# A change to a kernel

A Trainium2 kernel in raw Bass. Each change is traced through the code before it is run; then its result is given, and at the end why.

## The inputs

From the reference program:

~~~python
D_MODEL = 1024
BATCH = 1
SEQ = 1024
DEPTH = 1
DEC_BATCH = 8
DEC_SEQ = 4
PAST_LEN = 8192
PAGE_SIZE = 128
D_MIX = D_MODEL
D_CONV = D_MIX // 2
D_LRU = D_MIX - D_CONV
CONV_GROUPS = 8
LRU_HEADS = 8
LRU_HEAD_DIM = D_LRU // LRU_HEADS
CONV_WIDTH = 31
LRU_CONV_WIDTH = 4
LRU_C = 8.0
D_FF = 2816
D_PLE = 256
D_IN = 2 * D_CONV + 2 * D_LRU
EPS = 1e-6
FFN_RES_WEIGHT = 0.5
kernel_name = "hymba_conformer_rglru_macaron_step"
~~~

The reference program's inputs, by name, type and shape:

~~~text
x_prompt: float32 [1, 1024, 1024]
x_sample: float32 [8, 4, 1024]
cache_conv: float32 [1, 8, 30, 512]
state_lru_conv: float32 [1, 8, 3, 512]
state_lru_h: float32 [1, 8, 512]
p_prompt: float32 [1, 1, 1024, 256]
p_sample: float32 [1, 8, 4, 256]
ffn1_pre_g: float32 [1, 1024]
ffn1_post_g: float32 [1, 1024]
ffn1_w_gu: float32 [1, 1024, 5632]
ffn1_w_down: float32 [1, 2816, 1024]
mix_pre_g: float32 [1, 1024]
mix_post_g: float32 [1, 1024]
w_in: float32 [1, 1024, 2048]
conv_w: float32 [1, 31, 512]
conv_b: float32 [1, 512]
conv_norm_g: float32 [1, 512]
lru_conv_w: float32 [1, 4, 512]
lru_conv_b: float32 [1, 512]
lru_wa: float32 [1, 8, 64, 64]
lru_ba: float32 [1, 512]
lru_wx: float32 [1, 8, 64, 64]
lru_bx: float32 [1, 512]
lru_lambda: float32 [1, 512]
w_out: float32 [1, 1024, 1024]
ffn2_pre_g: float32 [1, 1024]
ffn2_post_g: float32 [1, 1024]
ffn2_w_gu: float32 [1, 1024, 5632]
ffn2_w_down: float32 [1, 2816, 1024]
ple_norm_g: float32 [1, 1024]
ple_w_gate: float32 [1, 1024, 1024]
ple_w_proj: float32 [1, 256, 1024]
ple_post_g: float32 [1, 1024]
~~~

## The kernel

This version passes the check below. Parts that the changes do not touch are left out, as marked.

~~~python
from contextlib import ExitStack
import concourse.bass as bass
from concourse import mybir
F32 = mybir.dt.float32
F32R = mybir.dt.float32r
ALU = mybir.AluOpType
ACT = mybir.ActivationFunctionType
P = 128
D = 1024
KT = D // P
FF = 2816
NJ = 4
PLE = 256
PT = PLE // P
SEQ, NB, DEC = 1024, 8, 4
TOK = SEQ + NB * DEC
NC = 3
C = TOK // NC
LAST = SEQ - 2 * C
CW, LW = 31, 4
CH, LH = CW - 1, LW - 1
BLK = 32
NBLK = 2 * NB + 1 + SEQ // BLK
NOUT = NBLK - 1
CG = 8
CSLOT = BLK // CG
EPS = 1e-6
G = 2
NI = FF // P // G
WIDE = 256
HALF = KT * WIDE // 2
PAIRS = KT // 2
SQ = 3
BANKS = 6
# ... lines 35 to 43 left out
OUT_UNITS = ((0, 1, 2, 3), (2, 3, 4, 5), (4, 5, 6, 7))
def out_tiles(c):
    return [2 * (n % 4) + t for n in OUT_UNITS[c] for t in range(2)]
PLE_SEQ = [(c, n) for c in range(NC) for n in OUT_UNITS[c]]
def ring_plan():
    at, n = {}, 0
    def put(*key):
        nonlocal n
        at[key if len(key) > 1 else key[0]] = n
        n += 1
    def put_ple(c, v, ts):
        for t in ts:
            put("ple", c, v % 4, t)
# ... lines 57 to 84 left out
    for c in range(NC):
        for m in out_tiles(c):
            put("wout", c, m)
    at["ffn", 1] = n
    n += NI * STEP
    for u in PLE_SEQ[:2]:
        put_ple(*u, (0, 1))
    for c in range(NC):
        for k in range(PT):
# ... lines 94 to 109 stand in the diff
         + [("conv", c, NJ) for c in range(NC)]
         + [(n, c, KT) for c in range(NC) for n in ("post2", "pre3")]
         + [(n, c, KT) for c in range(NC) for n in ("post3", "pre4")]
         + [("post4", c, KT) for c in range(NC)])
NORM = {(n, c): i for i, (n, c, _) in enumerate(NORMS)}
TILES = [t for _, _, t in NORMS]
BEHIND = [i for i, (n, _, _) in enumerate(NORMS) if not n.startswith("pre")]
SQ0 = [sum(TILES[:i]) for i in range(len(TILES) + 1)]
ADD0 = [sum(t - 1 for t in TILES[:i]) for i in range(len(TILES) + 1)]
CHAIN = list(range(len(NORMS)))
CHAIN[NORM["pre3", 0]], CHAIN[NORM["post2", 1]] = NORM["post2", 1], NORM["pre3", 0]
POS = {i: n for n, i in enumerate(CHAIN)}
PAIR_SLOTS = ((0, 1), (2, 3, 4), (5, 6, 7), (8, 9, 10), (11, 12, 13), (14, 15))
def aux_plan():
    at, n = {}, 0
# ... lines 125 to 132 stand in the diff
        for t in slots:
            at["conv", t] = n
            n += 1
# ... lines 136 to 139 left out
    for i in CHAIN[first:]:
        norm(i)
    return at
RING, RING_N = ring_plan()
AUX = aux_plan()
WIDE0 = {"ffn1": 0, "mix": 2 * NI, "ffn2": 2 * NI + 16, "ple": 4 * NI + 16}
N_WIDE = WIDE0["ple"] + 8
# ... lines 147 to 169 left out
def cols(c):
    return slice(C * c, C * c + C)
def build(nc, a, out):
    ctx = ExitStack()
    with ctx:
        base = (nc.sbuf_base + 63) // 64 * 64
        at = [base]
        def place(name, shape, dt=F32, offset=None):
            size = 4
            for s in shape[1:]:
                size *= s
            if offset is None:
                offset = at[0]
                at[0] += (size + 31) // 32 * 32
            t = nc.alloc_sbuf_tensor_at(name, [P] + list(shape[1:]), dt, offset=offset)
            return t, offset, offset + (size + 31) // 32 * 32
        def tile(name, shape, dt=F32):
            return place(name, shape, dt)[0]
        x_hi = tile("x_hi", [P, KT, TOK], F32R)
        x_lo = tile("x_lo", [P, KT, TOK], F32R)
        w_hi = [tile(f"w_hi{s}", [P, KT * WIDE], F32R) for s in range(2)]
        w_lo = [tile(f"w_lo{s}", [P, KT * WIDE], F32R) for s in range(2)]
        raw = tile("raw", [P, KT * WIDE])
        rstd_pre = tile("rstd_pre", [P, TOK])
        rstd_post, norm_at, _ = place("rstd_post", [P, 2, C])
# ... lines 195 to 201 stand in the diff
        eps_t = tile("eps_t", [P, 1])
        sp = tile("sp", [P, 8, NJ])
        st_out = tile("st_out", [P, NJ, 36])
        pool0 = at[0]
        acc = tile("acc", [P, KT, TOK])
        a_hi = tile("a_hi", [P, G, TOK], F32R)
        a_lo = tile("a_lo", [P, G, TOK], F32R)
        wd_hi, wd_at, _ = place("wd_hi", [P, G * D], F32R)
        wd_lo = tile("wd_lo", [P, G * D], F32R)
        tmp_g, tmp_at, _ = place("tmp_g", [P, 2, C])
# ... lines 212 to 214 left out
        rawd, rawd_at, _ = place("rawd", [P, G * D])
        ffn_end = at[0]
        x_in = place("x_in", [P, 3 * NC - 1, D], offset=pool0)[0]
        x_in8 = place("x_in8", [P, 1, D], offset=wd_at + 4096)[0]
# ... lines 219 to 225 stand in the diff
        row = 4 * TOK
        gt_size = 4 * NBLK * BLK
        gt_last, _, e = place("gt_last", [P, NBLK, BLK], offset=g_at)
        gsrc = [place(f"gsrc{b}", [P, SEQ + NB * BLK], offset=g_at + gt_size * b)[0] for b in range(2)]
        conv_mid = place("conv_mid", [P, TOK], offset=g_at + gt_size)[0]
        even_at = g_at + gt_size + 4 * (SEQ + NB * BLK)
        gt_even, _, mix_end = place("gt_even", [P, NBLK, BLK], offset=even_at)
        gt_odd, _, eo = place("gt_odd", [P, NBLK, BLK], offset=yl_at + 6 * row)
        assert eo <= g_at
        assert max(ffn_end, mix_end) <= nc.sbuf_usable_end, (ffn_end, mix_end, nc.sbuf_usable_end)
        zt, _, e = place("zt", [P, SEQ // BLK + NB, BLK], offset=norm_at)
        assert e <= sq_at
        zs = place("zs", [P, NB, BLK], offset=sq_at)[0]
        rev, _, e = place("rev", [P, NJ, 4 * BLK], offset=norm_at)
# ... lines 240 to 242 left out
        hs = place("hs", [P, NJ, TOK], offset=yl_at + 4 * row)[0]
        gate_raw = place("gate_raw", [P, 2, NJ, P], offset=yl_at + 2 * row)[0]
        ux_p, _, e = place("ux_p", [P, 2, LH + C], offset=yh_at)
        ux_s, _, e = place("ux_s", [P, 2, NB, LH + DEC], offset=e)
        lru_q = place("lru_q", [P, 2, C], offset=e)[0]
        xc_hi, _, e = place("xc_hi", [P, 2, C], F32R, offset=e)
        lru_a = place("lru_a", [P, 2, C], offset=e)[0]
        xc_lo, _, e = place("xc_lo", [P, 2, C], F32R, offset=e)
        gw_hi, _, e = place("gw_hi", [P, 2, NJ, P], F32R, offset=e)
        gw_lo, _, e = place("gw_lo", [P, 2, NJ, P], F32R, offset=e)
        xc, _, e = place("xc", [P, 2, C], offset=e)
        lru_r, _, e = place("lru_r", [P, 2, C], offset=e)
        lru_i, _, e = place("lru_i", [P, 2, C], offset=e)
        toep_first, _, e = place("toep_first", [P, CG, 2, P], offset=e)
        assert e <= yl_at
        glu = place("glu", [P, 2, C], offset=yl_at + 4 * row)[0]
        oc, _, e = place("oc", [P, KT, C], offset=g_at)
        st_stage, _, e = place("st_stage", [P, NJ * P], offset=e)
        ge, _, e = place("ge", [P, 2, C], offset=e)
        assert e <= mix_end
        toep_dram = nc.dram_tensor("toeplitz", (NJ * P, 2, BLK, BLK), F32, kind="Internal").ap()
        ps = ctx.enter_context(nc.psum_tensor("ps", [P, BANKS, 512], F32))
        ps_aux = ctx.enter_context(nc.psum_tensor("ps_aux", [P, 2, 512], F32))
        def f32(t):
            return t.bitcast(F32)
        def oc_tile(c, m, n=1):
            return oc[:, m:m + n, :] if c == 0 else acc[:, m:m + n, cols(c - 1)]
        def acc_tile(c, m, n=1):
# ... lines 271 to 276 stand in the diff
                return rstd_pre[:, cols(c)]
            return rstd_post[:, BEHIND.index(i) % 2, :]
        def vec(name, k):
            return params[:, ROW[name] + k:ROW[name] + k + 1]
# ... lines 281 to 288 left out
        def sem(name):
            return ctx.enter_context(nc.semaphore(name))
# ... lines 291 to 293 left out
        psum_full = sem("psum_full")
        psum_free = sem("psum_free")
# ... lines 296 to 299 left out
        wide_lo = sem("wide_lo")
# ... lines 301 to 310 left out
        root_done = sem("root_done")
        spread_out = sem("spread_out")
# ... lines 313 to 348 left out
        conv_out = [sem(f"conv_out{j}") for j in range(NJ)]
        states_out = sem("states_out")
        p_read = sem("p_read")
# ... lines 352 to 358 stand in the diff
        down_src = [a[f"ffn{f}_w_down"][0].rearrange("(i t p) n -> i p t n", t=G, p=P)
                    for f in (1, 2)]
        win_src = a["w_in"][0].rearrange("(k p) (u n) -> u p k n", p=P, n=WIDE)
# ... lines 362 to 399 left out
        def load_x(eng, c):
            for q in range(3):
                n, r0 = (P, C * c + P * q) if q < 2 else (C - 2 * P, C * c + 2 * P)
# ... lines 403 to 409 left out
        def load_rows(eng, half):
# ... lines 411 to 420 left out
            eng.dma_start(st_rows[NB * LH:NB * LH + NB, :], a["state_lru_h"][0]).then_inc(rows_in, 16)
# ... lines 422 to 426 left out
        def inverse(i):
            b = 4 * (POS[i] % 2)
            return std[:, b:b + 3]
        @block.sync
        def _(sp_eng):
            eng = sp_eng
            def load_wide(v, src=None):
                src = wide_src(v) if src is None else src
                for h in range(2):
                    if not isinstance(v, int) or v > 0:
                        eng.wait_ge(wide_lo, v * 2 + (h - 1))
# ... lines 438 to 444 left out
            def ffn_loads(f):
# ... lines 446 to 450 left out
                    load_down(i + d0, down_src[f][i])
                    load_wide(i * 2 + (v0 + 2), gu_src[f][0, i + 1])
                    load_wide(i * 2 + (v0 + 3), gu_src[f][1, i + 1])
# ... lines 454 to 469 stand in the diff
            load_x(eng, 2)
            load_wide(1)
            ffn_loads(0)
# ... lines 473 to 487 left out
            for g, name in enumerate(("lru_wa", "lru_wx")):
                w = a[name][0].rearrange("(j two) r n -> two r j n", two=2)
                for half in range(2):
                    eng.dma_start(gate_raw[64 * half:64 * half + 64, g, :, 64 * half:64 * half + 64],
                                  w[half]).then_inc(gate_in, 16)
# ... lines 493 to 502 left out
            for dst, r in ((out["lconv_p"][0, 0], 0),
                           (out["lconv_s"][0].rearrange("b w n -> (b w) n"), LH),
                           (out["h_p"][0], LH + NB * LH), (out["h_s"][0], LH + NB * LH + 1)):
                eng.dma_start(dst, st_stage[r:r + dst.shape[0], :]).then_inc(states_out, 16)
# ... lines 507 to 510 left out
            eng.wait_ge(x_lo_done, 3 * PAIRS + PAIRS)
# ... lines 512 to 514 left out
            for c in range(NC):
                for q in range(3):
                    n, r0 = (P, C * c + P * q) if q < 2 else (C - 2 * P, C * c + 2 * P)
                    if c == 2 and q == 2:
                        n = LAST - 2 * P
                        eng.dma_start(p_in[n:n + NB * DEC, 8, :],
                                      a["p_sample"][0].rearrange("b t n -> (b t) n")
                                      ).then_inc(p_read, 16)
                    eng.dma_start(p_in[0:n, 3 * c + q, :], a["p_prompt"][0, 0, r0:r0 + n, :]
# ... lines 524 to 533 stand in the diff
        @block.gpsimd
        def _(eng):
            eng.memset(ident[:, :], 0.0).then_inc(const_ready, 1)
            eng.memset(ones[:, 0:1], 1.0 / (P * KT)).then_inc(const_ready, 1)
            eng.memset(ones[:, 1:2], 1.0 / (P * NJ)).then_inc(const_ready, 1)
            eng.memset(eps_t[:, :], EPS).then_inc(const_ready, 1)
            eng.memset(std[:, 12:15], -0.5).then_inc(const_ready, 1)
            eng.wait_ge(const_ready, 5)
            eng.affine_select(out=ident[:, :], in_=ident[:, :], compare_op=ALU.not_equal, fill=1.0,
                              base=0, pattern=[[-1, P]], channel_multiplier=1
                              ).then_inc(const_ready, 1)
            def load_cache(j):
                for q in range(4):
                    n0 = P * j + BLK * q
                    eng.dma_start(gt(j)[BLK * q + 2:BLK * q + BLK, 0:2 * NB:2, :],
                                  a["cache_conv"][0, :, :, n0:n0 + BLK].rearrange("b w n -> w b n")
                                  ).then_inc(cache_in[j % 2], 16)
            def store_states(j):
                eng.wait_ge(gt_done, 2 * j + 2)
                eng.wait_ge(cache_in[j % 2], 64 * (j // 2 + 1))
                for q in range(4):
                    r0, n0 = BLK * q, P * j + BLK * q
                    eng.dma_start(out["conv_p"][0, 0, :, n0:n0 + BLK],
                                  gt(j)[r0 + 2:r0 + BLK, NBLK - 1, :]).then_inc(conv_out[j], 16)
# ... lines 558 to 560 left out
                    eng.dma_start(out["conv_s"][0, :, CH - DEC:CH, n0:n0 + BLK].rearrange(
                        "b w n -> w b n"), gt(j)[r0:r0 + DEC, 1:2 * NB:2, :]).then_inc(conv_out[j], 16)
            def zero_blocks(j, n):
                eng.memset(gt(j)[:, 0:2 * NB, :], 0.0).then_inc(gt_zero, 1)
                eng.memset(gt(j)[:, 2 * NB, :], 0.0).then_inc(gt_zero, 1)
                eng.wait_ge(gt_zero, 2 * n + 2)
                load_cache(j)
            def inverse_root(name, c):
                i = NORM[name, c]
                if POS[i] > 1:
                    eng.wait_ge(aux_full, AUX["spread", CHAIN[POS[i] - 2]] + 1)
                eng.wait_ge(mean_done, POS[i] + 1)
                eng.tensor_tensor(inverse(i), std[:, 8:11], std[:, 12:15], ALU.pow
                                  ).then_inc(root_done, 1)
# ... lines 575 to 579 left out
            eng.wait_ge(psum_full, RING["ffn", 0] + NI * STEP)
# ... lines 581 to 585 left out
            eng.wait_ge(x_lo_done, 3 * PAIRS)
            eng.wait_ge(sq_done, SQ0[NORM["pre2", 2] + 1])
# ... lines 588 to 602 left out
        def _(eng):
            def bank(n, ncols=C):
                if n >= BANKS:
                    eng.wait_ge(psum_free, n - BANKS + 1)
                return ps[:, n % BANKS, 0:ncols]
            def bank_at(base_n, off):
                eng.wait_ge(psum_free, base_n + (off - BANKS + 1))
# ... lines 610 to 616 left out
            def tile_product(dst, s, t, c, mid=None, xs=(x_hi, x_lo)):
                for k in range(KT):
                    wh, wl = wide(s, k, t)
                    mm = passes(dst, wh, wl, xs[0][:, k, cols(c)], xs[1][:, k, cols(c)],
                                k == 0, k == KT - 1)
                    if k == KT - 1:
                        mm.then_inc(psum_full, 1)
                    if mid:
                        mid(k)
            def start_products(c, ts, mid=None):
                dsts = [bank(RING["first", c, t]) for t in ts]
                for k in range(KT):
                    if c == 0 and k % 4 == 0 and ts[0] != 3:
                        eng.wait_ge(wide_lo, ts[0] + k // 4 + 1)
                    eng.wait_ge(psum_free, RING["xT", c, k] + 1)
                    for dst, t in zip(dsts, ts):
                        wh, wl = wide(t // 2, k, t % 2)
                        mm = passes(dst, wh, wl, x_hi[:, k, cols(c)], x_lo[:, k, cols(c)],
                                    k == 0, k == KT - 1)
                        if k == KT - 1:
                            mm.then_inc(psum_full, 1)
                    if mid:
                        mid(k)
            def norm_sum(name, c):
                i = NORM[name, c]
                n = AUX["norm", i]
                eng.wait_ge(add_done, ADD0[i + 1])
                if i == FIRST:
# ... lines 645 to 650 stand in the diff
                    mm = eng.matmul(ps_aux[:, n % 2, q:q + 1], ssum[:, i % 2, t0:t0 + P],
                                    scale, start=True, stop=True)
                mm.then_inc(aux_full, 1)
            def norm_spread(name, c):
                i = NORM[name, c]
                n = AUX["spread", i]
                eng.wait_ge(root_done, POS[i] + 1)
                if i == FIRST:
                    eng.wait_ge(aux_free, LAST_GATED)
                elif i > 0:
                    eng.wait_ge(spread_out, POS[i])
                for q in range(3):
                    w = min(P, C - P * q)
                    mm = eng.matmul(ps_aux[:, n % 2, P * q:P * q + w],
                                    inverse(i)[:, q:q + 1].broadcast_to([P, P]), ident[:, P - w:P],
                                    start=True, stop=True)
                mm.then_inc(aux_full, 1)
            def down_products(f, i, c, ms=range(KT), mid=None):
                Q = NI * NC * G * f
                eng.wait_ge(a_lo_done, i * (NC * G) + (Q + 2 * c + 2))
                for m in ms:
                    off = down_tile(f, i, c, m)
                    bank_at(i * STEP, off)
                    dst = ps[:, off % BANKS, 0:C]
                    for t in range(G):
                        sl = slice(t * D + m * P, t * D + m * P + P)
                        mm = passes(dst, wd_hi[:, sl], wd_lo[:, sl], a_hi[:, t, cols(c)],
                                    a_lo[:, t, cols(c)], t == 0, t == G - 1)
                    mm.then_inc(psum_full, 1)
# ... lines 680 to 690 left out
            def wide_ready(f, i, s):
                eng.wait_ge(wide_lo, i * 4 + (2 * WIDE0[f"ffn{f + 1}"] + 2 * (s + 1)))
# ... lines 693 to 700 left out
            def ffn_first(f, x0, mid):
                for c in range(NC):
                    eng.wait_ge(x_lo_done, x0 + PAIRS * (c + 1))
# ... lines 704 to 734 left out
            def to_features(src, n, c, k):
                dst = bank(n)
                for q in range(3):
                    w = min(P, C - P * q)
                    mm = eng.transpose(dst[:, P * q:P * q + w],
                                       src(3 * c + q)[0:w, k * P:k * P + P], ident[0:w, 0:w])
                mm.then_inc(psum_full, 1)
# ... lines 742 to 749 left out
            dst = bank(RING["params"], 512)
# ... lines 751 to 753 left out
            for j in range(NJ):
                mm = eng.transpose(dst[:, 2 * P + 32 * j:2 * P + 32 * j + 32],
                                   st_rows[0:32, j * P:j * P + P], ident[0:32, 0:32])
            mm.then_inc(psum_full, 1)
# ... lines 758 to 780 left out
            def vg_group(c, ns, mid=None):
                dsts = [bank(RING["vg", c, n]) for n in ns]
                for k in range(KT):
                    if k % 2 == 0:
                        eng.wait_ge(x_lo_done, PAIRS * c + k // 2 + 1)
                    for dst, n in zip(dsts, ns):
                        wh, wl = wide(n // 2, k, n % 2)
                        mm = passes(dst, wh, wl, x_hi[:, k, cols(c)], x_lo[:, k, cols(c)],
                                    k == 0, k == KT - 1)
                        if k == KT - 1:
                            mm.then_inc(psum_full, 1)
# ... lines 792 to 803 left out
            eng.wait_ge(wide_lo, 2 * (WIDE0["mix"] + 1))
            eng.wait_ge(x_lo_done, PAIRS)
            for n in range(4):
                if n == 2:
                    eng.wait_ge(wide_lo, 2 * (WIDE0["mix"] + 2))
# ... lines 809 to 820 left out
            def in_unit(u, behind=None, mid=None):
                eng.wait_ge(wide_lo, 2 * (WIDE0["mix"] + u + 1))
# ... lines 823 to 828 left out
            def conv_slot(t):
# ... lines 830 to 833 left out
                elif t == 1:
                    eng.wait_ge(spread_out, FIRST)
# ... lines 836 to 841 left out
                for cc in range(CG):
                    dst = ps_aux[:, n % 2, cc * NOUT:cc * NOUT + NOUT]
                    for back in range(2):
                        mm = eng.matmul(dst, toep(t)[:, cc, back, :],
                                        gt(j)[:, 1 - back:1 - back + NOUT, CG * s + cc],
                                        start=back == 0, stop=back == 1)
                mm.then_inc(aux_full, 1)
            in_unit(2, mid=lambda c, t, k: (c, t, k) == (0, 0, 1) and norm_spread("pre2", 2))
            in_unit(3)
            for p, slots in enumerate(PAIR_SLOTS):
                u, c = 4 + p // NC, p % NC
                if c == 0:
                    eng.wait_ge(wide_lo, 2 * (WIDE0["mix"] + u + 1))
# ... lines 855 to 871 left out
            eng.wait_ge(psum_free, n - BANKS + 1)
            for j in range(NJ):
                mm = eng.transpose(ps[0:36, n % BANKS, j * P:j * P + P], st_out[:, j, :], ident[:, :])
            mm.then_inc(psum_full, 1)
            in_unit(7, lambda n: gelu_hook(n + 6))
            def out_unit(c, n):
                v = WIDE0["mix"] + 8 + n
                eng.wait_ge(wide_lo, 2 * (v + 1))
# ... lines 880 to 904 left out
            def first_norms(c, t, k):
# ... lines 906 to 913 left out
                if (c, t, k) == (2, 0, 4):
                    norm_sum("pre3", 2)
                if (c, t, k) == (2, 1, 3):
                    norm_spread("pre3", 2)
            ffn_first(1, 3 * PAIRS, first_norms)
            with eng.Fori(1, NI - 1) as i:
                ffn_step(1, i)
            ffn_last(1, "post3", "pre4")
            def p_to_features():
                eng.wait_ge(p_read, 16 * 10)
# ... lines 924 to 935 stand in the diff
                q = n % 4
                for t in range(2):
                    dst = bank(RING["ple", c, q, 2 + t])
                    for k in range(PT):
                        sl = slice(k * D + (2 * q + t) * P, k * D + (2 * q + t) * P + P)
                        mm = passes(dst, wd_hi[:, sl], wd_lo[:, sl], a_hi[:, k, cols(c)],
                                    a_lo[:, k, cols(c)], k == 0, k == PT - 1)
                    mm.then_inc(psum_full, 1)
            def ple_unit(s, mid=None):
# ... lines 945 to 962 stand in the diff
            eng.wait_ge(down_lo, 2 * NI + 1)
            eng.wait_ge(psum_free, RING["pT", 2, 1] + 1)
            ple_proj(*PLE_SEQ[0])
            ple_proj(*PLE_SEQ[1])
            ple_unit(2)
            ple_unit(3)
            def fifth(t, k):
                if (t, k) == (0, 3):
                    norm_sum("pre4", 1)
                if (t, k) == (1, 1):
                    norm_spread("pre4", 1)
                if (t, k) == (1, 7):
                    norm_sum("post3", 2)
            def ninth(t, k):
                if (t, k) == (0, 3):
                    norm_sum("pre4", 2)
                if (t, k) == (1, 1):
                    norm_spread("pre4", 2)
                if (t, k) == (1, 6):
                    norm_sum("post4", 0)
            ple_unit(4, fifth)
# ... lines 984 to 997 stand in the diff
            own = [0]
            def done(ins):
                own[0] += 1
                ins.then_inc(act_own, 1)
                eng.wait_ge(act_own, own[0])
            def split_half(v, h, s=None, gain=None, last_use=None):
# ... lines 1004 to 1007 left out
                if last_use is not None and h == 0:
                    eng.wait_ge(psum_full, last_use)
                eng.wait_ge(raw_in[h], v * 16 + 16)
                if gain is None:
                    sl = slice(h * HALF, (h + 1) * HALF)
                    eng.activation(w_hi[s][:, sl], raw[:, sl], ACT.Copy).then_inc(wide_hi, 1)
# ... lines 1014 to 1021 left out
            def split_down(d, last_use=None):
                if last_use is not None:
                    eng.wait_ge(psum_full, last_use)
                eng.wait_ge(rawd_in, d * 16 + 16)
                eng.activation(wd_hi[:, :], rawd[:, :], ACT.Copy).then_inc(down_hi, 1)
            def square(i, m, src, src_sem=None, count=None, offset=0.0):
                if src_sem is not None:
                    eng.wait_ge(src_sem, count)
                if m == 0:
                    if i > 1:
                        eng.wait_ge(aux_full, AUX["norm", i - 2] + 1)
                    dst = ssum[:, i % 2, :]
                else:
# ... lines 1035 to 1037 left out
                    dst = sq[:, n % SQ, :]
                eng.activation(dst, src, ACT.Square, bias=offset).then_inc(sq_done, 1)
            def mean(name, c):
# ... lines 1041 to 1043 left out
                if i > 0:
                    eng.wait_ge(root_done, POS[i])
                eng.activation(std[:, 8:11], ps_aux[:, n % 2, 0:3], ACT.Identity, bias=eps_t[:, :]
                               ).then_inc(mean_done, 1)
            def spread(name, c):
                i = NORM[name, c]
                n = AUX["spread", i]
                eng.wait_ge(aux_full, n + 1)
                eng.activation(rstd_tile(i), ps_aux[:, n % 2, 0:C], ACT.Copy).then_inc(spread_out, 1)
# ... lines 1053 to 1056 left out
            def apply_pair(name, c, x0, src, q):
                i = NORM[name, c]
                eng.wait_ge(x_new, x0 + PAIRS * c + q + 1)
# ... lines 1060 to 1070 left out
            def hidden_hi(f, i, c, h):
                R, Q = RING["ffn", f], NI * NC * G * f
                eng.wait_ge(prod_done, NC * G * i + (Q + 2 * c + h + 1))
                if not isinstance(i, int) or i:
                    eng.wait_ge(psum_full, STEP * i + (R - STEP + 4 * NC + KT * (c + 1)))
                eng.activation(a_hi[:, h, cols(c)], tmp_a[:, h, :], ACT.Copy).then_inc(a_hi_done, 1)
# ... lines 1077 to 1116 left out
            def ffn_last(f, post, pre, x0):
                i = NI - 1
                half = halves(f, i)
# ... lines 1120 to 1158 left out
            def feature(c, ks):
                for k in ks:
                    n = RING["xT", c, k]
                    eng.wait_ge(psum_full, n + 1)
# ... lines 1163 to 1200 left out
            def p_to_features():
                for c in range(NC):
                    for k in range(PT):
                        n = RING["pT", c, k]
                        eng.wait_ge(psum_full, n + 1)
# ... lines 1206 to 1235 left out
            eng.activation(gw_hi[:, :, :, :], gate_raw[:, :, :, :], ACT.Copy).then_inc(gw_hi_done, 1)
            split_wide(WIDE0["mix"] + 3)
            def conv_evict(t):
# ... lines 1239 to 1246 left out
                eng.activation(zt[:, SEQ // BLK:, CG * s:CG * s + CG], src[:, 0:2 * NB:2, :],
                               ACT.Copy).then_inc(aux_free, 1)
# ... lines 1249 to 1253 left out
            def lru_high(p):
# ... lines 1255 to 1257 left out
                eng.activation(xc_hi[:, :, :], xc[:, :, :], ACT.Copy).then_inc(xc_hi_done, 1)
            def lru_gates(p):
                if p:
                    eng.wait_ge(scan_done, 2 * p)
                for x in (2 * p, 2 * p + 1):
                    j, t = lru_tile(x)[0], x % 2
                    for which, dst, bias in (("r", lru_r, "lru_ba"), ("i", lru_i, "lru_bx")):
                        n = AUX[which, x]
                        eng.wait_ge(aux_full, n + 1)
                        eng.activation(dst[:, t, :], ps_aux[:, n % 2, 0:C], ACT.Sigmoid,
                                       bias=vec(bias, j)).then_inc(aux_free, 1)
# ... lines 1269 to 1310 left out
            def conv_silu(c):
                for j in range(NJ):
                    eng.wait_ge(cn_done, NJ * c + j + 1)
                    done(eng.activation(conv_row(j)[:, cols(c)], conv_row(j)[:, cols(c)], ACT.Silu,
                                        scale=vec("conv_norm_g", j)))
# ... lines 1316 to 1338 left out
            def oc_copy(c, m):
                n = RING["wout", c, m]
                eng.wait_ge(psum_full, n + 1)
# ... lines 1342 to 1403 left out
            def first_down(c, m):
                n = down_tile(1, 0, c, m)
                if m == 0:
                    eng.wait_ge(x_lo_done, 3 * PAIRS + PAIRS * (c + 2))
                    eng.wait_ge(psum_free, n)
                eng.wait_ge(psum_full, n + 1)
# ... lines 1410 to 1438 left out
            def gates(s, ts=(0, 1)):
                c, n = PLE_SEQ[s]
                for t in ts:
                    eng.wait_ge(psum_free, RING["ple", c, n % 4, t] + 1)
                    z = acc[:, 2 * (n % 4) + t, cols(c)]
                    eng.activation(z, z, ACT.Sigmoid).then_inc(gate_sig, 1)
            def gate_unit(s):
                gates(s)
                next_split(s)
            def next_split(s):
                c, n = PLE_SEQ[s]
                if c == 2 and n < 6 or c < 2 and n not in OUT_UNITS[c + 1]:
                    split_wide(WIDE0["ple"] + n + 2)
            def z_squares(c, ms=range(KT)):
                i = NORM["post4", c]
                for b in ms:
# ... lines 1455 to 1472 stand in the diff
            gates(0)
            pre4_pair(1, 1)
            next_split(0)
            gates(1)
            p_to_features()
            next_split(1)
            pre4_pair(1, 2)
            gate_unit(2)
            pre4_pair(1, 3)
            gate_unit(3)
# ... lines 1483 to 1485 left out
            spread("pre4", 1)
            gates(4)
            mean("post3", 2)
# ... lines 1489 to 1494 stand in the diff
            z_squares(0)
            mean("pre4", 2)
            spread("pre4", 2)
            gates(8)
            mean("post4", 0)
# ... lines 1500 to 1518 stand in the diff
            def mark(ins):
                own[0] += 1
                ins.then_inc(dve_own, 1)
# ... lines 1522 to 1525 left out
            def bank(n):
                eng.wait_ge(psum_full, n + 1)
                return ps[:, n % BANKS, 0:C]
            def bank_at(reg, n):
                eng.wait_ge(psum_full, reg + (n + 1))
                return ps[:, n % BANKS, 0:C]
            def split_tile(v, k, s=None, gain=None):
# ... lines 1533 to 1535 left out
                if k % 4 == 0:
                    eng.wait_ge(wide_hi, v * 2 + (h + 1))
                    if gain is None:
                        sl = slice(h * HALF, (h + 1) * HALF)
                        eng.tensor_tensor(w_lo[s][:, sl], raw[:, sl], f32(w_hi[s][:, sl]),
                                          ALU.subtract).then_inc(wide_lo, 1)
# ... lines 1542 to 1546 left out
                if k % 4 == 3:
                    ins.then_inc(wide_lo, 1)
# ... lines 1549 to 1558 left out
            def add_square(i, m):
# ... lines 1560 to 1562 left out
                eng.tensor_tensor(ssum[:, i % 2, :], ssum[:, i % 2, :], sq[:, (ADD0[i] + m - 1) % SQ, :],
                                  ALU.add
                                  ).then_inc(add_done, 1)
            def add_squares(name, c):
                i = NORM[name, c]
                for m in range(1, TILES[i]):
                    add_square(i, m)
            def rstd(name, c):
# ... lines 1571 to 1576 stand in the diff
                                           ALU.mult))
                eng.wait_ge(dve_own, n)
                for h in range(2):
                    t = src(c, m + h)[:, 0, :]
                    n = mark(eng.scalar_tensor_tensor(t, t, gain(m + h),
                                                      f32(x_hi[:, m + h, cols(c)]),
                                                      ALU.mult, ALU.add))
                if mid:
                    mid()
                eng.wait_ge(dve_own, n)
                eng.tensor_tensor(two, two, f32(x_lo[:, m:m + 2, cols(c)]), ALU.add
                                  ).then_inc(x_new if pre else y_fin, 1)
                for p in ((q - 1, q) if q == 3 else (q - 1,)):
                    if pre and p >= 0:
                        eng.wait_ge(x_hi_done, x0 + PAIRS * c + p + 1)
# ... lines 1592 to 1597 left out
            def scaled(f, i, c, h, up):
# ... lines 1599 to 1603 left out
                eng.tensor_tensor((tmp_u if up else tmp_g)[:, h, :], src, rstd_pre[:, cols(c)],
                                  ALU.mult).then_inc(psum_free, 1)
# ... lines 1606 to 1653 left out
            def down(f, i, c, m):
                off = down_tile(f, i, c, m)
                src = bank_at(i * STEP, off)
                if isinstance(i, int) and i == 0:
                    eng.tensor_copy(acc[:, m, cols(c)], src).then_inc(psum_free, 1)
# ... lines 1659 to 1751 left out
            def vectors():
                eng.wait_ge(psum_full, RING["params"] + 1)
# ... lines 1754 to 1790 left out
            def low(c, k):
                n = RING["xT", c, k]
                eng.wait_ge(sq_done, SQ0[NORM["pre1", c]] + k + 1)
# ... lines 1794 to 1854 left out
            def glu_mult(k, c, j):
                eng.wait_ge(sig_done, k + 1)
                w = parts(c)
                dst = gsrc[j % 2][:, C * c:C * c + w]
                ins = eng.tensor_tensor(dst, dst, glu[:, k % 2, 0:w], ALU.mult)
                if c == 2:
                    dst = new_tokens(j)
# ... lines 1862 to 1876 left out
            eng.wait_ge(psum_full, RING["vg", 0, 0] + 1)
# ... lines 1878 to 1898 left out
            eng.wait_ge(psum_full, RING["ffn", 0] + NI * STEP)
# ... lines 1900 to 1913 left out
            def to_channels(j):
# ... lines 1915 to 1918 left out
                eng.tensor_copy(conv_row(j)[:, SEQ:TOK].rearrange("p (b t) -> p b t", b=NB),
                                zs[:, :, 0:DEC]).then_inc(conv_back, 1)
# ... lines 1921 to 1993 left out
            def lru_one_minus(p):
                eng.wait_ge(lru_act, 5 * p + 5)
                eng.scalar_tensor_tensor(lru_q[:, :, :], lru_q[:, :, :], 1.0, lru_r[:, :, :], ALU.add,
                                         ALU.mult).then_inc(lru_gain, 1)
# ... lines 1998 to 2080 left out
            for n in range(12):
# ... lines 2082 to 2084 left out
                if n == 6:
                    split_wide(WIDE0["mix"] + 8)
                    k = RING["state"]
                    eng.wait_ge(psum_full, k + 1)
                    eng.tensor_copy(st_stage[0:36, :], ps[0:36, k % BANKS, :]).then_inc(psum_free, 1)
# ... lines 2090 to 2152 left out
            with eng.Fori(1, NI - 1) as i:
                ffn_step(1, i)
            ffn_last(1, "post3", "pre4", 6 * PAIRS)
# ... lines 2156 to 2168 stand in the diff
            def next_split(s):
                c, n = PLE_SEQ[s]
                if c == 2 and n < 6 or c < 2 and n not in OUT_UNITS[c + 1]:
                    split_wide(WIDE0["ple"] + n + 2)
            def ple_unit(s):
                gates(s)
                gated(s)
# ... lines 2176 to 2181 stand in the diff
            gates(0)
            post3_pair(1, 1)
            next_split(0)
            gates(1)
            p_to_features()
            gated(0)
            gated(1)
            next_split(1)
# ... lines 2190 to 2195 left out
            gates(4)
            gated(4)
            next_split(4)
            for q in range(4):
                post3_pair(2, q)
                if q < 3:
                    ple_unit(5 + q)
            add_squares("post4", 0)
# ... lines 2204 to 2232 stand in the diff
    return 2 * u + t, c, t
_INS = ["x_prompt", "x_sample", "cache_conv", "state_lru_conv", "state_lru_h", "p_prompt",
        "p_sample", "ffn1_pre_g", "ffn1_post_g", "ffn1_w_gu", "ffn1_w_down", "mix_pre_g",
# ... lines 2236 to 2238 left out
        "ple_post_g"]
_OUTS = [("y_prompt", (1, SEQ, D)), ("y_sample", (NB, DEC, D)), ("conv_p", (1, 1, CH, NJ * P)),
# ... lines 2241 to 2259 left out
~~~

## The check

Each version is built for the chip and then run in the instruction-level simulator with its race detector on. The run must end, and the outputs must be finite and agree with the reference within bounds. A version can fail by a data race, a semaphore race, a deadlock, NaN or inf, wrong values, a read of memory that it has not written, or a refusal by the build. The simulator fills memory that was never written with NaN and refuses most reads of bytes that still belong to an earlier tile.

## Change 1, to the kernel above

~~~diff
--- before.py
+++ after.py
@@ -94,16 +94,21 @@
             put("pT", c, k)
     for u in PLE_SEQ[:2]:
         put_ple(*u, (2, 3))
-    for c, v in PLE_SEQ[2:]:
-        for t in range(4):
-            put_ple(c, v, (t,))
-            if (c, v, t) == (2, 7, 0):
-                for s in range(6):
-                    put("yT", 0, s)
-    for s in range(6):
-        put("yT", 1, s)
-    for s in range(6):
-        put("yT", 2, s)
+    for c, v in PLE_SEQ[2:11]:
+        put_ple(c, v, range(4))
+        if (c, v) == PLE_SEQ[7]:
+            for h in range(6):
+                put("x", 1, h)
+    for h in range(6):
+        put("y", 0, h)
+    for h in range(6):
+        put("y", 1, h)
+    for t, hs in ((0, range(3)), (1, range(3, 6)), (2, ()), (3, ())):
+        put_ple(*PLE_SEQ[11], (t,))
+        for h in hs:
+            put("x", 2, h)
+    for h in range(6):
+        put("y", 2, h)
     return at, n
 NORMS = ([("pre1", c, KT) for c in range(NC)]
          + [(n, c, KT) for c in range(NC) for n in ("post1", "pre2")]
@@ -125,8 +130,11 @@
     first = NORM["conv", 0]
     def norm(i):
         nonlocal n
-        at["norm", i], at["spread", i] = n, n + 1
-        n += 2
+        at["norm", i] = n
+        n += 1
+        if i < NORM["post4", 1]:
+            at["spread", i] = n
+            n += 1
     for i in CHAIN[:first]:
         norm(i)
     for p, slots in enumerate(PAIR_SLOTS):
@@ -195,7 +203,8 @@
         ssum = tile("ssum", [P, 2, C])
         std = tile("std", [P, 16])
         sq, sq_at, _ = place("sq", [P, SQ, C])
-        ident = tile("ident", [P, P])
+        ident, ident_at, _ = place("ident", [P, P])
+        ident_r = place("ident_r", [P, P], F32R, offset=ident_at)[0]
         ones = tile("ones", [P, P])
         params = tile("params", [P, 3 * P])
         half_g = tile("half_g", [P, 2 * KT])
@@ -219,7 +228,8 @@
         rows = place("rows", [P, 3 * P], offset=wd_at)[0]
         st_rows = place("st_rows", [P, NJ * P], offset=wd_at + 4 * 3 * P)[0]
         p_in = place("p_in", [P, 3 * NC, PLE], offset=tmp_at)[0]
-        y_stage = place("y_stage", [P, 2, D], offset=rawd_at)[0]
+        y_stage, _, e = place("y_stage", [P, 9, D // 2], offset=tmp_at)
+        assert e <= ffn_end
         at[0] = pool0
         y_hi, yh_at, _ = place("y_hi", [P, KT, TOK], F32R)
         y_lo, yl_at, g_at = place("y_lo", [P, KT, TOK], F32R)
@@ -271,6 +281,14 @@
             return acc[:, m:m + n, cols(c)]
         def piece(i):
             return x_in[:, i, :] if i < 3 * NC - 1 else x_in8[:, 0, :]
+        def tokens(c, h):
+            return C * c + min(P * (h % 3), C - P)
+        def y_piece(c, h):
+            if c == 1:
+                return y_stage[:, h, :]
+            if h < 3:
+                return y_stage[:, 6 + h, :]
+            return raw[:, 512 * (h - 3):512 * (h - 3) + 512]
         def rstd_tile(i):
             name, c, _ = NORMS[i]
             if name.startswith("pre"):
@@ -352,7 +370,8 @@
         pt_hi = sem("pt_hi")
         gate_sig = sem("gate_sig")
         y_fin = sem("y_fin")
-        y_out = [sem(f"y_out{s}") for s in range(2)]
+        y_gain = sem("y_gain")
+        y_out = [sem(f"y_out{c}") for c in range(NC)]
         block = ctx.enter_context(nc.Block())
         gu_src = [a[f"ffn{f}_w_gu"][0].rearrange("(k p) (s i n) -> s i p k n", p=P, s=2, n=WIDE)
                   for f in (1, 2)]
@@ -454,16 +473,17 @@
                 load_down(d0 + NI - 1, down_src[f][NI - 1])
                 load_wide(v0 + 2 * NI)
                 load_wide(v0 + 2 * NI + 1)
-            def store(n):
-                c, q = divmod(n, 3)
-                w, r0 = min(P, C - P * q), C * c + P * q
-                eng.wait_ge(psum_free, RING["yT", c, 2 * q + 1] + 1)
-                if n == 8:
-                    w = LAST - 2 * P
-                    eng.dma_start(out["y_sample"].rearrange("b t n -> (b t) n"),
-                                  y_stage[w:w + NB * DEC, n % 2, :]).then_inc(y_out[n % 2], 16)
-                eng.dma_start(out["y_prompt"][0, r0:r0 + w, :], y_stage[0:w, n % 2, :]
-                              ).then_inc(y_out[n % 2], 16)
+            def store(c, h):
+                q, half = h % 3, h // 3
+                lo, r0, to = C * c + P * q - tokens(c, h), C * c + P * q, slice(512 * half, 512 * half + 512)
+                n = P - lo
+                eng.wait_ge(psum_free, RING["y", c, h] + 1)
+                if c == 2 and q == 2:
+                    n = LAST - 2 * P
+                    eng.dma_start(out["y_sample"].rearrange("b t n -> (b t) n")[:, to],
+                                  y_piece(c, h)[lo + n:P, :]).then_inc(y_out[c], 16)
+                eng.dma_start(out["y_prompt"][0, r0:r0 + n, to], y_piece(c, h)[lo:lo + n, :]
+                              ).then_inc(y_out[c], 16)
             load_rows(eng, 1)
             load_wide(0)
             load_x(eng, 1)
@@ -524,10 +544,11 @@
                                   ).then_inc(p_read, 16)
             for v in range(WIDE0["ple"] + 2, N_WIDE):
                 load_wide(v)
-            for n in range(9):
-                store(n)
-            for s in range(2):
-                eng.wait_ge(y_out[s], (96, 64)[s])
+            for c in range(NC):
+                for h in range(6):
+                    store(c, h)
+            for c in range(NC):
+                eng.wait_ge(y_out[c], (96, 96, 128)[c])
             for j in range(NJ):
                 eng.wait_ge(conv_out[j], 16 * 12)
             eng.wait_ge(states_out, 64)
@@ -645,6 +666,8 @@
                     eng.wait_ge(aux_free, LAST_GATED - 1)
                 elif i > 0:
                     eng.wait_ge(mean_done, POS[i])
+                if i == NORM["post4", 2]:
+                    eng.wait_ge(spread_out, POS[NORM["post4", 0]] + 1)
                 scale = ones[:, 0:1] if TILES[i] == KT else ones[:, 1:2]
                 for q in range(3):
                     t0 = min(P * q, C - P)
@@ -924,12 +947,12 @@
                 for c in range(NC):
                     for k in range(PT):
                         to_features(lambda i: p_in[:, i, :], RING["pT", c, k], c, k)
-            def ple_gates(c, n, mid=None):
+            def ple_gates(c, n, mid=None, ts=(0, 1)):
                 v = WIDE0["ple"] + n
                 eng.wait_ge(wide_lo, 2 * (v + 1))
                 if n == OUT_UNITS[c][0]:
                     eng.wait_ge(x_lo_done, 6 * PAIRS + PAIRS * (c + 1))
-                for t in range(2):
+                for t in ts:
                     tile_product(bank(RING["ple", c, n % 4, t]), v % 2, t, c,
                                  mid and (lambda k: mid(t, k)))
             def ple_proj(c, n):
@@ -945,18 +968,26 @@
                 ple_gates(*PLE_SEQ[s], mid)
                 ple_proj(*PLE_SEQ[s])
             def to_tokens(c):
-                for q in range(3):
-                    w = min(P, C - P * q)
-                    for half in range(2):
-                        n = RING["yT", c, 2 * q + half]
-                        eng.wait_ge(psum_free, n - BANKS + 1)
-                        for k in range(4):
-                            kk = 4 * half + k
-                            eng.wait_ge(y_fin, PAIRS * c + kk // 2 + 1)
-                            mm = eng.transpose(ps[0:w, n % BANKS, k * P:k * P + P],
-                                               acc[:, kk, C * c + P * q:C * c + P * q + w],
-                                               ident[:, :])
-                        mm.then_inc(psum_full, 1)
+                for h in range(6):
+                    t0, dst = tokens(c, h), bank(RING["y", c, h], 512)
+                    for k in range(4):
+                        kk = 4 * (h // 3) + k
+                        if c == 0:
+                            eng.wait_ge(y_fin, kk // 2 + 1)
+                        else:
+                            eng.wait_ge(y_gain, KT * (c - 1) + out_tiles(c).index(kk) + 1)
+                        mm = eng.transpose(dst[:, k * P:k * P + P], acc[:, kk, t0:t0 + P], ident[:, :])
+                    mm.then_inc(psum_full, 1)
+            def x_to_tokens(c, hs):
+                for h in hs:
+                    t0, dst = tokens(c, h), bank(RING["x", c, h], 512)
+                    for k in range(4):
+                        kk, to = 4 * (h // 3) + k, slice(k * P, k * P + P)
+                        eng.matmul(dst[:, to], x_hi[:, kk, t0:t0 + P], ident_r[:, :], start=True,
+                                   stop=False)
+                        mm = eng.matmul(dst[:, to], x_lo[:, kk, t0:t0 + P], ident_r[:, :],
+                                        start=False, stop=True)
+                    mm.then_inc(psum_full, 1)
             ple_gates(*PLE_SEQ[0])
             ple_gates(*PLE_SEQ[1])
             p_to_features()
@@ -984,14 +1015,17 @@
             ple_unit(5, lambda t, k: (t, k) == (0, 2) and norm_spread("post3", 2))
             ple_unit(6)
             ple_unit(7)
+            x_to_tokens(1, range(6))
             ple_unit(8, ninth)
             ple_unit(9, lambda t, k: (t, k) == (0, 3) and norm_spread("post4", 0))
-            tenth = {(0, 2): norm_sum, (1, 2): norm_spread}
-            ple_unit(10, lambda t, k: (t, k) in tenth and tenth[t, k]("post4", 1))
-            ple_unit(11, lambda t, k: (t, k) == (0, 7) and to_tokens(0))
+            ple_unit(10, lambda t, k: (t, k) == (1, 2) and norm_sum("post4", 1))
+            to_tokens(0)
+            to_tokens(1)
+            for t in range(2):
+                ple_gates(*PLE_SEQ[11], ts=(t,))
+                x_to_tokens(2, range(3 * t, 3 * t + 3))
+            ple_proj(*PLE_SEQ[11])
             norm_sum("post4", 2)
-            norm_spread("post4", 2)
-            to_tokens(1)
             to_tokens(2)
         @block.scalar
         def _(eng):
@@ -1455,18 +1489,21 @@
                     m = out_tiles(c)[b]
                     square(i, b, acc[:, m, cols(c)], psum_free,
                            RING["ple", c, m // 2, 2 + m % 2] + 1)
-            def stage_out(c):
-                for q in range(3):
-                    w, n = min(P, C - P * q), 3 * c + q
-                    if n >= 2:
-                        eng.wait_ge(y_out[n % 2], 16 * (n // 2))
-                    for half in range(2):
-                        k = RING["yT", c, 2 * q + half]
-                        eng.wait_ge(psum_full, k + 1)
-                        if q + half == 0:
-                            eng.wait_ge(psum_free, k)
-                        eng.activation(y_stage[0:w, n % 2, 512 * half:512 * half + 512],
-                                       ps[0:w, k % BANKS, :], ACT.Copy).then_inc(psum_free, 1)
+            def to_rows(what, c, hs):
+                for h in hs:
+                    n = RING[what, c, h]
+                    if h == 3 and c == 0:
+                        eng.wait_ge(wide_lo, 2 * N_WIDE)
+                    if h == 0 and c == 2:
+                        eng.wait_ge(y_out[0], 96)
+                    eng.wait_ge(psum_full, n + 1)
+                    eng.wait_ge(psum_free, n)
+                    eng.activation(y_piece(c, h), ps[:, n % BANKS, :], ACT.Copy).then_inc(psum_free, 1)
+            def gained(c, ms=range(KT)):
+                for b in ms:
+                    m = out_tiles(c)[b]
+                    z = acc[:, m, cols(c)]
+                    eng.activation(z, z, ACT.Copy, scale=vec("ple_post_g", m)).then_inc(y_gain, 1)
             def pre4_pair(c, q):
                 apply_pair("pre4", c, 6 * PAIRS, acc_tile, q)
             split_down(2 * NI, RING["ffn", 1] + NI * STEP)
@@ -1489,6 +1526,8 @@
             next_split(4)
             spread("post3", 2)
             for q in range(4):
+                if q == 3:
+                    to_rows("x", 1, range(6))
                 pre4_pair(2, q)
                 if q < 3:
                     gate_unit(5 + q)
@@ -1500,19 +1539,21 @@
             next_split(8)
             spread("post4", 0)
             z_squares(1)
-            gate_unit(9)
+            gates(9)
+            next_split(9)
+            gained(1)
             mean("post4", 1)
-            spread("post4", 1)
-            gate_unit(10)
+            gates(10)
             z_squares(2, range(6))
+            to_rows("y", 0, range(6))
+            gained(2, range(6))
             gates(11, (0,))
-            stage_out(0)
+            to_rows("x", 2, range(3))
             gates(11, (1,))
+            to_rows("x", 2, range(3, 6))
             z_squares(2, (6, 7))
             mean("post4", 2)
-            spread("post4", 2)
-            stage_out(1)
-            stage_out(2)
+            gained(2, (6, 7))
         @block.vector
         def _(eng):
             own = [0]
@@ -1571,6 +1612,9 @@
                 i = NORM[name, c]
                 eng.wait_ge(spread_out, POS[i] + 1)
                 return rstd_tile(i)
+            def bank_last(n):
+                eng.wait_ge(psum_free, n)
+                return bank(n)
             def apply_pair(post, c, x0, src, gain, pre, q, mid=None):
                 r, m, two = rstd(post, c), 2 * q, src(c, 2 * q, 2)
                 n = mark(eng.tensor_tensor(two, two, r.unsqueeze(1).broadcast_to([P, 2, C]),
@@ -2156,13 +2200,13 @@
             def gates(s, ts=(0, 1)):
                 c, n = PLE_SEQ[s]
                 for t in ts:
-                    src = bank(RING["ple", c, n % 4, t])
+                    src = bank_last(RING["ple", c, n % 4, t])
                     eng.tensor_tensor(acc[:, 2 * (n % 4) + t, cols(c)], src, rstd("pre4", c), ALU.mult
                                       ).then_inc(psum_free, 1)
             def gated(s):
                 c, n = PLE_SEQ[s]
                 for t in range(2):
-                    src = bank(RING["ple", c, n % 4, 2 + t])
+                    src = bank_last(RING["ple", c, n % 4, 2 + t])
                     eng.wait_ge(gate_sig, 2 * s + t + 1)
                     z = acc[:, 2 * (n % 4) + t, cols(c)]
                     eng.tensor_tensor(z, src, z, ALU.mult).then_inc(psum_free, 1)
@@ -2176,6 +2220,16 @@
                 next_split(s)
             def finish(c, q):
                 apply_pair("post4", c, None, acc_tile, lambda m: vec("ple_post_g", m), None, q)
+            def finish_rows(c):
+                i = NORM["post4", c]
+                eng.wait_ge(root_done, POS[i] + 1)
+                for h in range(6):
+                    n, y = RING["y", c, h], y_piece(c, h)
+                    eng.wait_ge(psum_full, n + 1)
+                    eng.wait_ge(psum_free, n)
+                    r = inverse(i)[:, h % 3:h % 3 + 1]
+                    eng.scalar_tensor_tensor(y, ps[:, n % BANKS, :], r, y, ALU.mult, ALU.add
+                                             ).then_inc(psum_free, 1)
             def post3_pair(c, q):
                 apply_pair("post3", c, 6 * PAIRS, acc_tile, half_gain(1), "pre4", q)
             split_down(2 * NI)
@@ -2204,29 +2258,23 @@
             gates(8)
             gated(8)
             next_split(8)
+            finish(0, 0)
             add_squares("post4", 1)
-            finish(0, 0)
-            finish(0, 1)
             gates(9)
             gated(9)
             next_split(9)
-            finish(0, 2)
-            finish(0, 3)
-            ple_unit(10)
-            finish(1, 0)
-            gates(11, (0,))
+            for q in range(1, 4):
+                finish(0, q)
+            gates(10)
+            gated(10)
             for m in range(1, 6):
                 add_square(NORM["post4", 2], m)
-            finish(1, 1)
-            eng.wait_ge(psum_free, RING["ple", 2, 3, 1])
-            gates(11, (1,))
+            finish_rows(1)
+            gates(11)
             gated(11)
             add_square(NORM["post4", 2], 6)
             add_square(NORM["post4", 2], 7)
-            finish(1, 2)
-            finish(1, 3)
-            for q in range(4):
-                finish(2, q)
+            finish_rows(2)
 def lru_tile(x):
     u, r = divmod(x, 6)
     c, t = divmod(r, 2)
~~~

### Trace

1. Hunks in order.
 - `ring_plan`: `yT` entries go; `x`/`y` entries come, x1 after unit 7, y0 and y1 after unit 10, x2 inside unit 11, y2 last.
 - `aux_plan`: no `spread` for post4 1 and 2.
 - `ident_r`: F32R name over `ident`.
 - `y_stage`: [P,9,512] at `tmp_at`.
 - `tokens`, `y_piece`: staging indices, part in `raw`.
 - Semaphores `y_gain`, `y_out[c]`.
 - SP `store(c, h)` and final waits 96, 96, 128.
 - PE: extra `norm_sum` wait, `ts` in `ple_gates`, new `to_tokens`, `x_to_tokens`, new tail order.
 - ACT: `to_rows`, `gained`, new tail.
 - DVE: `bank_last`, `finish_rows`, new tail.

2. Ring against PE order. The ring runs gates 0, gates 1, pT, projections 0 and 1, units 2 to 7, x1(6), units 8 to 10, y0(6), y1(6), u11 t0, x2(0-2), t1, x2(3-5), t2, t3, y2(6). PE issues `ple_unit(7)`, `x_to_tokens(1, range(6))`, units 8, 9, 10, `to_tokens(0)`, `to_tokens(1)`, then per t `ple_gates(ts=(t,))` and three x pieces, then `ple_proj`, then `to_tokens(2)`. Both lists agree, and each piece increments `psum_full` once.

3. `psum_free` has two incrementing engines. Can increments swap? DVE's `gates`/`gated` use `bank_last` (`wait_ge(psum_free, n)`), `finish_rows` waits `psum_free >= n`, and ACT's `to_rows` waits the same. Each release in the changed section therefore follows all lower ring numbers, so no other increment can meet a wait early. The left-out pT releases are not altered.

4. Does that serial chain lock up?
 - Around x1: ACT passes `gate_unit(7)`, then `to_rows("x", 1)`, then `pre4_pair(2, 3)`. DVE finishes unit 7 before `post3_pair(2, 3)`, whose `x_hi_done` wait needs ACT after x1. PE supplies x1 right after unit 7, and c=1 residuals were ready at unit 4. No cycle.
 - DVE `finish(0, 0)` now precedes `add_squares("post4", 1)`. It needs `spread("post4", 0)`, which ACT issues before `z_squares(1)`; PE gives that spread in unit 9 at (0,3), whose weights (n=5) were split at s=5. No cycle.
 - ACT `mean("post4", 1)` needs PE unit 10 (1,2), whose `add_done` comes before DVE `gates(9)`. Fine.
 - ACT `to_rows("y", 0)` needs `finish(0, 3)` and `gated(10)`; DVE reaches both without later ACT work.
 - DVE `finish_rows(1)` needs y1 from PE: `gained(1)` is already issued, y0 banks are released by ACT. It then releases t0; ACT gates t0, releases x2(0-2); DVE t1; ACT gates t1, x2(3-5); DVE `gated(11)` with `gate_sig` 24; ACT `z_squares(2, (6, 7))`; DVE adds; PE `norm_sum`; ACT mean, last gains; PE `to_tokens(2)`; DVE `finish_rows(2)`. The chain closes.

5. Aux banks. Let post4 0 have norm a and spread a+1; post4 1 norm is a+2, post4 2 norm a+3. a+2 shares a bank with a: the `mean_done >= POS` wait covers it. a+3 shares with a+1: the new `wait_ge(spread_out, POS[post4 0] + 1)` covers it. GpSimd's `AUX["spread", CHAIN[POS[i] - 2]]` asks for pre4 2 and post4 0, both still planned, so no missing key.

6. Inverse slots. post4 0 and 2 share one parity, post4 1 has the other. post4 2's root waits for the post4 0 spread on PE. `finish_rows(1)` reads a slot no later root writes, after `root_done >= POS + 1`.

7. Row mapping. `tokens(c, h)` starts at 0, 128, 224 within the chunk, as `t0 = min(P * q, C - P)` does in `norm_sum`, so partition p of `inverse(i)[:, h % 3]` is the right token. Stores for q=2 take lo = 256 − 224 = 32, n = 96. For c=2, LAST = 320, so n = 64: rows 32–95 go to the prompt and rows 96–127 (32) to samples. c=2 makes 6 + 2 stores, 128; the others 96. Counts agree.

8. Arithmetic. The old result was z·rstd·gain + x_hi + x_lo. Now, for c=1 and c=2, `gained` scales z by feature while features are on partitions, the transpose turns it, and `scalar_tensor_tensor` multiplies by the per-token root and adds x. Squares are taken before gain: `z_squares(1)` precedes `gained(1)`, and the range(6) and (6, 7) parts are ordered likewise. PE's `y_gain` count uses `out_tiles(c).index(kk)`, matching the issue order: for c=1 the order is 4,5,6,7,0,1,2,3.

9. PSUM groups in `x_to_tokens`: four start/stop pairs in one bank, each finished before the next start. The Trainium skill's PSUM page says a starting matmul clears bits over the bank, not data, so earlier columns survive.

10. Staging memory. `y_stage` takes 9·2048 = 18432 B. `tmp_g` is 2816 B, rawd 8192 B. The lines between are left out; the printed `assert e <= ffn_end` decides, and `p_in` of 9216 B at `tmp_at` beside a live `rawd` implies at least four such tiles (11264 + 8192 = 19456). Do x1 writes destroy `p_in` or `rawd`? PE's pT transposes complete before `psum_full` of x1. DVE's last `rawd` read is behind `down_lo`, on which PE waits before `ple_proj(*PLE_SEQ[0])`. Closed.

11. `raw` pieces, columns 0–1535 of 2048. ACT waits `wide_lo >= 2 * N_WIDE` at c=0, h=3. The last split (n=5 gives ple+7) is at `next_split(9)` on both engines, earlier in each stream. For c=2 the same pieces are reused after `y_out[0] >= 96`, the full six stores. c=1 pieces are not reused.

12. Operand legality. `scalar_tensor_tensor` has one PSUM input, one SBUF input, a `[P,1]` scalar, all from partition 0. `activation(..., ACT.Copy, scale=vec(...))` uses a per-partition scale, which the skill's ScalarE page allows. `ident_r` is written under `ident` as 0/1, exact in a rounded format; `const_ready` ordering is as for the transposes already done on PE. Whether the build demands a rounding producer for an F32R name is not printed; the name has no writer of its own. This is left as residual risk.

13. Weighing. No printed line gives a race, a cycle or a wrong index. The riskiest new access is c=2 reuse of c=0 staging, closed by `eng.wait_ge(y_out[0], 96)`; second is the F32R alias. The forecast is a pass, with the build's view of `ident_r` as the chief doubt.

Verdict before the run: it passes the check (chance of passing: 77 in 100).

### Result

The version read memory that it had not written, or went out of bounds.

~~~text
RuntimeError: Attempt to read data for sbuf tensor ident_r_62 (id: 19) accessed memory that's potentially conflicting with
  - ident_61 (line 192, 
~~~

## Trying a fix

The message, cut after "(line 192,", says that a read of `ident_r_62` touched bytes that conflict with `ident_61`. The change places `ident_r` with `offset=ident_at`, so both names cover the same 512 bytes per partition. Only `ident` is written there, by the memset and the `affine_select`; no instruction writes `ident_r`. The first `x_to_tokens` matmul then reads `ident_r[:, :]`, and the simulator finds the bytes owned by the other tensor. Steps 12 and 13 doubted only the rounding of this alias. A repair can give the F32R identity its own bytes, a write and a wait on PE. A copy is preferred to a bitcast of `ident`, which would leave no F32R producer as long as the `affine_select` writes through `ident`. `ones` uses only two printed columns, so shrinking it pays for nearly all of the new tile.

~~~diff
--- before.py
+++ after.py
@@ -204,7 +204,7 @@
         std = tile("std", [P, 16])
         sq, sq_at, _ = place("sq", [P, SQ, C])
-        ident, ident_at, _ = place("ident", [P, P])
-        ident_r = place("ident_r", [P, P], F32R, offset=ident_at)[0]
-        ones = tile("ones", [P, P])
+        ident = tile("ident", [P, P])
+        ident_r = tile("ident_r", [P, P], F32R)
+        ones = tile("ones", [P, 2])
         params = tile("params", [P, 3 * P])
         half_g = tile("half_g", [P, 2 * KT])
@@ -372,4 +372,5 @@
         y_fin = sem("y_fin")
         y_gain = sem("y_gain")
+        ident_done = sem("ident_done")
         y_out = [sem(f"y_out{c}") for c in range(NC)]
         block = ctx.enter_context(nc.Block())
@@ -980,4 +981,5 @@
                     mm.then_inc(psum_full, 1)
             def x_to_tokens(c, hs):
+                eng.wait_ge(ident_done, 1)
                 for h in hs:
                     t0, dst = tokens(c, h), bank(RING["x", c, h], 512)
@@ -1507,4 +1509,6 @@
             def pre4_pair(c, q):
                 apply_pair("pre4", c, 6 * PAIRS, acc_tile, q)
+            eng.wait_ge(const_ready, 6)
+            eng.activation(ident_r[:, :], ident[:, :], ACT.Copy).then_inc(ident_done, 1)
             split_down(2 * NI, RING["ffn", 1] + NI * STEP)
             gates(0)
~~~

`ident_r` now has its own bytes, one ACT write after all six `const_ready` increments, and a PE wait before each use, so the conflict is gone. ACT issues the copy before its work for the final units, so the wait closes no cycle. Space grows by 32 bytes: 512 for `ident_r`, less 480 from `ones`. The chief risks are a tight SBUF end, a left-out use of `ones`, and a later fault in the new tail. Chance of passing: 77 in 100.

The patched version passed the check.

The run confirms that `ident_r` with its own bytes, its ACT copy and the PE wait passes the check; the patched version was not run on a chip. The patch removes the ownership conflict and gives up 32 bytes per partition. No hunk was run alone.

## Why change 1 failed

The rule is the check's own: most reads through one tile of bytes that still belong to another are refused, even at the same offset. Before the change, every printed access to the identity went through `ident`, so the writer and the readers shared one allocation. The printed overlay `y_stage` keeps the rule as well, because `to_rows` writes it under its new name before anything reads it.

By the code a chip would likely be unharmed: both names have the same address, the bytes are fp32 0.0 and 1.0, and earlier PE transposes already read them. So the repair supplies what the check demands, and the identity's values do not change: it quiets the check and likely mends nothing that a chip would meet.

The trace in hindsight. Step 12 went wrong. It wrote "`ident_r` is written under `ident` as 0/1" and "the name has no writer of its own", which is the fault, then asked only whether the build wants a rounding producer. It assumed that a write under one allocation counts for another at the same offset. The check's text, "refuses most reads of bytes that still belong to an earlier tile", set beside the `place` call and the matmuls on `ident_r[:, :]`, decided it before the run. Step 13 then carried the alias as a doubt about the build, when the simulator was the one to object.

Step 10 rightly named `assert e <= ffn_end` as what decides, and it held, since the run reached the simulator. Its sums, 18432, 11264 and 19456, recount correctly, as do the store counts and row splits of step 7. The failing run tested nothing after the refused read; the patched version ran the whole new tail and passed.

To carry over. When a change lays a second named allocation over bytes that another one holds, whatever the dtypes, check that some instruction writes those bytes through that allocation before the first read; a tile of its own, filled by a copy and waited on, meets this checker's rule.
